# A change to a kernel

A Trainium2 kernel in raw Bass. Each change is traced through the code before it is run; then its result is given, and at the end why.

## The inputs

From the reference program:

~~~python
D_MODEL = 1024
BATCH = 1
SEQ = 512
DEPTH = 2
GROUP_WIDTH = D_MODEL // 4
N_GROUP_HEADS = 4
HEAD_DIM = GROUP_WIDTH // N_GROUP_HEADS
SC_KERNEL = 3
CF_KERNEL = 31
FFN_KERNEL = 3
MOBA_BLOCK = 256
MOBA_TOPK = 3
QUERY_BLOCK = 128
ROPE_THETA = 500000.0
ROPE_DIM = HEAD_DIM // 4
MLA_Q_RANK = 3 * GROUP_WIDTH // 2
MLA_KV_RANK = GROUP_WIDTH // 2
MLA_NOPE_DIM = HEAD_DIM
MLA_ROPE_DIM = HEAD_DIM // 2
MLA_V_DIM = HEAD_DIM
D_FF = ((8 * D_MODEL // 3 + 127) // 128) * 128
EPS = 1e-6
NEG = -1e30
SC_COLS = 3 * GROUP_WIDTH
CF_COLS = 2 * GROUP_WIDTH
MOBA_COLS = 3 * GROUP_WIDTH
MLA_COLS = MLA_Q_RANK + MLA_KV_RANK + MLA_ROPE_DIM
IN_COLS = SC_COLS + CF_COLS + MOBA_COLS + MLA_COLS
SPLITS = (SC_COLS, SC_COLS + CF_COLS, SC_COLS + CF_COLS + MOBA_COLS)
MIX_WIDTH = 4 * GROUP_WIDTH
kernel_name = "hybrid_parallel_conv_moba_mla_block"
_drawn_inputs = setup_inputs
def setup_inputs(seed: int = 0) -> dict:
    key = jax.random.key(seed)
    ks = jax.random.split(key, 20)
    f32 = jnp.float32
    def nrm(k, shape, scale):
        return jax.random.normal(k, shape, f32) * scale
    def gain(k, shape):
        return 1.0 + 0.02 * jax.random.normal(k, shape, f32)
    L = DEPTH
    return {
        "x": jax.random.normal(ks[0], (BATCH, SEQ, D_MODEL), f32),
        "norm_mix_pre": gain(ks[1], (L, D_MODEL)),
        "norm_mix_post": gain(ks[2], (L, D_MODEL)),
        "norm_ffn_pre": gain(ks[3], (L, D_MODEL)),
        "norm_ffn_post": gain(ks[4], (L, D_MODEL)),
        "w_in": nrm(ks[5], (L, D_MODEL, IN_COLS), D_MODEL ** -0.5),
        "conv_a": nrm(ks[6], (L, SC_KERNEL, GROUP_WIDTH), SC_KERNEL ** -0.5),
        "conv_b": nrm(ks[7], (L, CF_KERNEL, GROUP_WIDTH), CF_KERNEL ** -0.5),
        "conv_b_bias": nrm(ks[8], (L, GROUP_WIDTH), 0.01),
        "ln_b_gain": gain(ks[9], (L, GROUP_WIDTH)),
        "ln_b_bias": nrm(ks[10], (L, GROUP_WIDTH), 0.01),
        "mla_q_norm": gain(ks[11], (L, MLA_Q_RANK)),
        "mla_kv_norm": gain(ks[12], (L, MLA_KV_RANK)),
        "w_uq": nrm(ks[13], (L, MLA_Q_RANK, N_GROUP_HEADS * (MLA_NOPE_DIM + MLA_ROPE_DIM)), MLA_Q_RANK ** -0.5),
        "w_ukv": nrm(ks[14], (L, MLA_KV_RANK, N_GROUP_HEADS * (MLA_NOPE_DIM + MLA_V_DIM)), MLA_KV_RANK ** -0.5),
        "w_out": nrm(ks[15], (L, MIX_WIDTH, D_MODEL), MIX_WIDTH ** -0.5),
        "w_ffn_up": nrm(ks[16], (L, D_MODEL, 2 * D_FF), D_MODEL ** -0.5),
        "conv_ffn": nrm(ks[17], (L, FFN_KERNEL, 2 * D_FF), FFN_KERNEL ** -0.5),
        "w_ffn_down": nrm(ks[18], (L, D_FF, D_MODEL), D_FF ** -0.5),
    }
def setup_inputs(seed=0):
    import zlib
    import numpy as np
    out = dict(_drawn_inputs(seed))
    spreads = {}
    factors = {'norm_ffn_post': 3.274,
     'conv_b_bias': 4.33,
     'ln_b_gain': 10.462,
     'ln_b_bias': 35.045,
     'mla_q_norm': 8.0,
     'mla_kv_norm': 8.0}
    for name, (base, spread) in spreads.items():
        noise = np.random.default_rng([zlib.crc32(name.encode()), seed]).standard_normal(out[name].shape)
        drawn = base * np.exp(spread * noise) if base else spread * noise
        out[name] = __import__('jax').numpy.asarray(drawn.astype(out[name].dtype))
    for name, factor in factors.items():
        out[name] = (out[name] * factor).astype(out[name].dtype)
    return out
~~~

## The kernel

This version passes the check below. Parts that the changes do not touch are left out, as marked.

~~~python
import concourse.bass as bass
from concourse import mybir
from contextlib import ExitStack
P = 128
T = 512
TC = T // P
D = 1024
KD = D // P
HALF = D // 2
DEPTH = 2
GW = 256
HEADS = 4
DH = 64
MLA_ROPE = 32
MLA_QK = DH + MLA_ROPE
Q_RANK, KV_RANK = 384, 128
D_FF = 2816
NF = D_FF // P
EPS = 1e-6
MASKED = -1e30
MOBA_SCALE = DH ** -0.5
MLA_SCALE = MLA_QK ** -0.5
CF_TAPS, SC_TAPS, FFN_TAPS = 31, 3, 3
SC0 = 0
CF0 = 3 * GW
MB0 = CF0 + 2 * GW
ML0 = MB0 + 3 * GW
KR0 = ML0 + Q_RANK + KV_RANK
SMALL = []
# ... lines 30 to 34 left out
NSMALL = _at
VC = {n: a for n, a, _ in SMALL}
VC["conv_ffn"] = NSMALL
NVEC = NSMALL + FFN_TAPS * 2 * NF
HALFROWS = NVEC // 2
W_IN_COLS = ([CF0 + GW, CF0, CF0 + GW + P, CF0 + P]
             + [MB0, MB0 + GW, MB0 + P, MB0 + GW + P]
             + [None, None]
             + [ML0 + Q_RANK, KR0 - DH]
             + [ML0, ML0 + P, ML0 + 2 * P]
             + [SC0 + 2 * GW, SC0, SC0 + GW, SC0 + 2 * GW + P, SC0 + P, SC0 + GW + P])
U_VAL = 8
U_KR = 11
U_UKV, U_UR, U_UQ = 21, 22, 23
U_OUT = 24
U_UP = U_OUT + 2 * KD
U_DOWN = U_UP + 2 * NF
NU = U_DOWN + 2 * NF
RAW, SPLIT = 3, 4
LEAD = 3
assert NU % SPLIT == 0
G_CF, G_QK, G_V, G_CKV, G_KR, G_CQ, G_SC = 0, 4, 8, 10, 11, 12, 15
G_MK, G_MV, G_MR, G_MQ, G_PV = 21, 23, 25, 26, 28
G_UP = 36
NG = G_UP + 2 * NF
STAT, SCORE0, PT_BANKS = 4, 5, (2, 3)
RING = (0, 1, 2, 3, 5, 6)
CF_BANK = 7
LATENT_BANKS = (5, 3, 6, 7, 0, 1, 2)
PV_BANKS = (0, 1, 7)
UP_BANKS = (4, 5, 6, 7)
MIX, FFN = 0, 1
def bank_of(g):
    if g < G_MK:
        return RING[g % len(RING)]
    if g < G_PV:
        return LATENT_BANKS[g - G_MK]
    if g < G_UP:
        return PV_BANKS[(g - G_PV) % 3]
    return UP_BANKS[(g - G_UP) % 4]
def bank_user(g):
    if bank_of(g) == CF_BANK:
        return None
    return max(u for u in range(g) if bank_of(u) == bank_of(g))
def y_bank(stage, c):
    return (4 + 2 * c) % 8 if stage == MIX else 2 * c
EVENTS = ["ckv", "cq", "ln"]
SQUARES = dict(ckv=1, cq=3, ln=2)
WIDTH = dict(ckv=KV_RANK, cq=Q_RANK, ln=GW)
NEV = len(EVENTS)
NSQ = sum(SQUARES.values())
NADD = NSQ - NEV
def squares_before(ev):
    return sum(SQUARES[e] for e in EVENTS[:EVENTS.index(ev)])
def adds_before(ev):
    return sum(SQUARES[e] - 1 for e in EVENTS[:EVENTS.index(ev)])
RMS_ORDER = [("y", 0), ("y", 1), ("x", 0), ("x", 1), ("y", 2), ("y", 3), ("x", 2), ("x", 3)]
def rms_no(l, stage, what, c):
    if l < 0:
        return c
    if (l, stage) == (DEPTH - 1, FFN):
        return TC + l * 16 + 8 + c
    return TC + l * 16 + stage * 8 + RMS_ORDER.index((what, c))
CF_VECTOR = {3: 2, 4: 1, 5: 1, 6: 1, 7: 1, 8: 4, 9: 4, 10: 4, 11: 2, 12: 4, 13: 4, 14: 3}
CF_SCALAR = {3: 1, **{g: 3 for g in range(4, 14)}}
assert sum(CF_VECTOR.values()) == CF_TAPS and sum(CF_SCALAR.values()) == CF_TAPS
N_ATT = 2 * HEADS * TC
NPROB = 3
TRAIL = 3
VALUES_AFTER = (3, 5, 6)
ATT_TAIL = TRAIL + 5
def hybrid_trunk_kernel(nc, inp, rope_tables, out):
# ... lines 107 to 109 left out
    ALU = mybir.AluOpType
    ACT = mybir.ActivationFunctionType
    def fp(ap):
        return ap.bitcast(f32)
    with ExitStack() as ctx:
        def sem(name):
            return ctx.enter_context(nc.semaphore(name))
        at = [-(-nc.sbuf_base // 32) * 32]
        def place(name, shape, dt, offset=None, width=4):
            size = width
            for n in shape[1:]:
                size *= n
            if offset is None:
                offset = at[0]
                at[0] += -(-size // 32) * 32
            return nc.alloc_sbuf_tensor_at(name, shape, dt, offset=offset)
        x = place("x", [P, TC, D], f32)
        xn = place("xn", [P, KD, 2, T], f32r)
        slots_at = at[0]
        hid = place("hid", [P, NF, 2, T], f32r)
        SLOT = 2 * T * 4
        raw = place("raw", [P, RAW, 8 * P], f32)
        wsp = place("wsp", [P, SPLIT, 2, 8 * P], f32r)
        ident = place("ident", [P, P], f32)
# ... lines 134 to 162 left out
        Y_SLOT = dict(a=0, b=2, c=4, d=6)
        QM, KM, VM, VL, CQN, CKVN, PT = 8, 10, 12, 14, 16, 19, 16
        def slot(n):
            return slots_at + n * SLOT
        vm = hid[:, VM:VM + 2, :, :].rearrange("p a b t -> p (a b t)").rearrange("p (s c d) -> p s c d", s=2, c=TC)
# ... lines 168 to 172 left out
        def pt_of(h, c, s):
            tile = pt_early if c < 2 else pt_late
            return tile[:, h % 2, s, 0:c + 1, (c % 2) * P:(c % 2 + 1) * P]
        cf_u = place("cf_u", [P, 2, T + CF_TAPS - 1], f32, slot(VL))
        sc_w = place("sc_w", [P, T], f32, slot(VL) + 5120)
        rot = place("rot", [P, 2, T], f32, slot(Y_SLOT["d"]))
        shuf = place("shuf", [P, T], f32, slot(Y_SLOT["d"] + 1))
        cf_th = place("cf_th", [P, 2, T], f32, slot(Y_SLOT["c"]))
        kr = place("kr", [P, 2, T], f32r, slot(Y_SLOT["c"] + 1))
        ml_rot = place("ml_rot", [P, T], f32, slot(Y_SLOT["d"]))
        ml_shuf = place("ml_shuf", [P, T], f32, slot(Y_SLOT["d"]) + 4 * T)
        ln_sq = place("ln_sq", [P, 2, T], f32, slot(Y_SLOT["d"] + 1))
        ml_rope = place("ml_rope", [P, 2, T], f32r, slot(Y_SLOT["d"] + 1))
        cf_tmp = place("cf_tmp", [P, 2, T], f32, slot(CQN + 2))
# ... lines 187 to 191 left out
        ps = ctx.enter_context(nc.psum_tensor("ps", [P, 8, T], f32))
        EV_BANK = dict(ckv=STAT, cq=STAT, ln=CF_BANK)
        EV_SQ = dict(ckv=sq, cq=sq, ln=ln_sq)
        EV_VAR = dict(ckv=var, cq=var, ln=ln_var)
        EV_RSTD = dict(ckv=rstd, cq=rstd, ln=ln_rstd)
# ... lines 197 to 202 left out
        hi_done = sem("hi_done")
# ... lines 204 to 215 left out
        group_done = sem("group_done")
# ... lines 217 to 246 left out
        vm_hi = sem("vm_hi")
        vm_ready = sem("vm_ready")
        vl_hi = sem("vl_hi")
        vl_ready = sem("vl_ready")
        lat_in = sem("lat_in")
        lat_norm = sem("lat_norm")
        lat_hi = sem("lat_hi")
        lat_ready = sem("lat_ready")
        kr_taken = sem("kr_taken")
        kr_done = sem("kr_done")
        kr_hi = sem("kr_hi")
        kr_lo = sem("kr_lo")
        kr_placed = sem("kr_placed")
        keys_moved = sem("keys_moved")
        queries_moved = sem("queries_moved")
# ... lines 262 to 280 left out
        tanh_done = sem("tanh_done")
        f_done = sem("f_done")
        f_hi = sem("f_hi")
        f_ready = sem("f_ready")
        stored = sem("stored")
        def weight_source(l, u):
            if u in (U_VAL, U_VAL + 1):
                r0 = (u - U_VAL) * 4 * P
                v = inp["w_in"][l, r0:r0 + 4 * P, MB0 + 2 * GW:MB0 + 3 * GW]
                return v.rearrange("(k p) n -> p k n", p=P), 4, 2 * P
            if u < U_UKV:
                n = P if u != U_KR else MLA_QK
                v = inp["w_in"][l, :, W_IN_COLS[u]:W_IN_COLS[u] + n]
                return v.rearrange("(k p) n -> p k n", p=P), KD, n
            if u == U_UKV:
                return inp["w_ukv"][l, :, :].rearrange("(k p) n -> p k n", p=P), 1, 2 * GW
            if u < U_OUT:
                c0, n = (GW, P) if u == U_UR else (0, GW)
                return inp["w_uq"][l, :, c0:c0 + n].rearrange("(k p) n -> p k n", p=P), 3, n
            if u < U_UP:
                k = (u - U_OUT) % KD
                return inp["w_out"][l, k * P:(k + 1) * P, :].rearrange("(k p) n -> p k n", p=P), 1, D
            if u < U_DOWN:
                j = u - U_UP
                c0 = (j % 2) * D_FF + (j // 2) * P
                return inp["w_ffn_up"][l, :, c0:c0 + P].rearrange("(k p) n -> p k n", p=P), KD, P
            k = (u - U_DOWN) % NF
            return inp["w_ffn_down"][l, k * P:(k + 1) * P, :].rearrange("(k p) n -> p k n", p=P), 1, D
        def unit_shape(u):
            if u in (U_VAL, U_VAL + 1):
                return 4, 2 * P
            if u == U_KR:
                return KD, MLA_QK
            if u == U_UKV:
                return 1, 2 * GW
            if u in (U_UR, U_UQ):
                return 3, P if u == U_UR else GW
            return (KD, P) if u < U_OUT or U_UP <= u < U_DOWN else (1, D)
        ROWS = 2 * (KD - 1) + 2 * (NF - 1)
        def released(l, u):
            if u < U_UKV:
                return group_done, l * NG + (u + 1 if u != U_VAL else u + 2)
            if u < U_OUT:
                return group_done, l * NG + (G_MR, G_MQ, G_PV)[u - U_UKV]
            if u < U_UP:
                half, k = divmod(u - U_OUT, KD)
                if k == KD - 1:
                    return y_done, l * 2 * TC + 2 * half + 2
                return row_done, l * ROWS + half * (KD - 1) + k + 1
            if u < U_DOWN:
                return group_done, l * NG + G_UP + u - U_UP + 1
            half, k = divmod(u - U_DOWN, NF)
            if k == NF - 1:
                return y_done, l * 2 * TC + TC + 2 * half + 2
            return row_done, l * ROWS + 2 * (KD - 1) + half * (NF - 1) + k + 1
        def weights(u):
            nk, n = unit_shape(u)
            return wsp[:, u % SPLIT, :, 0:nk * n].rearrange("p s (k n) -> p s k n", n=n)
        def split_hi(act, l, u):
            l, u = l + u // NU, u % NU
            if l == DEPTH:
                return
            nk, n = unit_shape(u)
            r, turn = (l * NU + u) % RAW, (l * NU + u) // RAW
            act.wait_ge(raw_in[r], 16 * (turn + 1))
            if l * NU + u >= SPLIT:
                s, count = released(*divmod(l * NU + u - SPLIT, NU))
                act.wait_ge(s, count)
            act.activation(wsp[:, u % SPLIT, 0, 0:nk * n], raw[:, r, 0:nk * n], ACT.Copy).then_inc(hi_done, 1)
        def split_lo(eng, l, u):
            l, u = l + u // NU, u % NU
            if l == DEPTH:
                return
            nk, n = unit_shape(u)
            eng.wait_ge(hi_done, l * NU + u + 1)
            eng.tensor_tensor(wsp[:, u % SPLIT, 1, 0:nk * n], raw[:, (l * NU + u) % RAW, 0:nk * n],
                              fp(wsp[:, u % SPLIT, 0, 0:nk * n]), ALU.subtract).then_inc(lo_done, 1)
        def col(l, name, c=0):
            a = VC[name] + c
            return vec_all[:, l, a:a + 1]
        def xn_at(c, q, s):
            return xn[:, 4 * q:4 * q + 4, s, c * P:(c + 1) * P]
        def xt_at(stage, c, q):
            return ps[:, y_bank(stage, c) + q, :].rearrange("p (k t) -> p k t", t=P)
        def norm_no(l, stage):
            return 2 * l + stage + 1
        block = ctx.enter_context(nc.Block())
        @block.sync
        def _(sp):
            x_v = inp["x"][0, :, :].rearrange("(c p) f -> p c f", p=P)
            def load_x(c):
                sp.dma_start(x[:, c, :], x_v[:, c, :]).then_inc(x_in[c], 16)
            def load(l, u):
                if l * NU + u >= RAW:
                    sp.wait_ge(lo_done, l * NU + u - RAW + 1)
                src, nk, n = weight_source(l, u)
                r = (l * NU + u) % RAW
                dst = raw[:, r, 0:nk * n].rearrange("p (k n) -> p k n", n=n)
                sp.dma_start(dst, src).then_inc(raw_in[r], 16)
            def load_gain(stage, i, name, l):
                sp.dma_start(gains[stage][:, i, :], inp[name][l, :].partition_broadcast(P)).then_inc(gain_in, 16)
            def place_heads(l):
                sp.wait_ge(group_done, l * NG + G_MK)
                sp.wait_ge(kr_lo, l + 1)
                for h in (1, 3):
                    sp.dma_start(fp(ml_k[h][DH:MLA_QK, :, :]), fp(kr[DH:MLA_QK, :, :])).then_inc(kr_placed, 16)
                sp.wait_ge(kn_ready, l * 2 + 2)
                for h in (1, 3):
                    sp.dma_start(fp(ml_k[h][0:DH, :, :]), fp(ml_k[h - 1][DH:P, :, :])).then_inc(keys_moved, 16)
                sp.wait_ge(qn_ready, l * 2 + 2)
                for h in (1, 3):
                    sp.dma_start(fp(ml_q[h][0:DH, :, :]), fp(ml_q[h - 1][DH:P, :, :])).then_inc(queries_moved, 16)
                sp.wait_ge(keys_moved, (l + 1) * 32)
                for h in (0, 2):
                    sp.dma_start(fp(ml_k[h][DH:MLA_QK, :, :]), fp(kr[DH:MLA_QK, :, :])).then_inc(kr_placed, 16)
                sp.wait_ge(rope_ready, l + 1)
                sp.wait_ge(queries_moved, (l + 1) * 32)
# ... lines 398 to 431 left out
        def _(pe):
            def product(dst, a, b, start, stop):
                pe.matmul(dst, a[0], b[0], start=start, stop=False, skip_group_check=True)
                pe.matmul(dst, a[0], b[1], start=False, stop=False, skip_group_check=True)
                return pe.matmul(dst, a[1], b[0], start=False, stop=stop, skip_group_check=True)
            def pair(tile, rows_=slice(0, P)):
                return tile[rows_, 0, :], tile[rows_, 1, :]
            def weights_ready(l, u):
                pe.wait_ge(lo_done, l * NU + u + 1)
            def dense(u, bank, rhs, m=P, c0=0, cols=slice(0, T), ks=None):
                w = weights(u)
                nk = len(rhs)
                for k in ks or range(nk):
                    last = product(ps[0:m, bank, cols], (w[:, 0, k, c0:c0 + m], w[:, 1, k, c0:c0 + m]), rhs[k],
                                   k == 0, k == nk - 1)
                return last
            x_pairs = [pair(xn[:, k]) for k in range(KD)]
            def bank_free(l, g):
                if g < G_QK:
                    s, count = (cf_tanh if g % 2 == 0 else glu_done), l * 2 + g // 2 + 1
                elif g < G_V:
                    s, count = qk_taken, l * 4 + g - G_QK + 1
                elif g < G_CKV:
                    s, count = vm_ready, l * 2 + g - G_V + 1
                elif g == G_CKV:
                    s, count = lat_in, l * 4 + 1
                elif g == G_KR:
                    s, count = kr_taken, l + 1
                elif g < G_SC:
                    s, count = lat_in, l * 4 + g - G_CQ + 2
                elif g < G_MK:
                    c, kind = divmod(g - G_SC, 3)
                    s, count = (sc_gate, sc_prod, sc_val)[kind], l * 2 + c + 1
                elif g < G_MV:
                    s, count = kn_ready, l * 2 + g - G_MK + 1
                elif g < G_MR:
                    s, count = vl_ready, l * 2 + g - G_MV + 1
                elif g == G_MR:
                    s, count = q_taken, l + 1
                elif g < G_PV:
                    s, count = qn_ready, l * 2 + g - G_MQ + 1
                elif g < G_UP:
                    s, count = pv_ready, l * 2 * HEADS + g - G_PV + 1
                else:
                    s, count = taps_done, l * 2 * NF + g - G_UP + 1
                pe.wait_ge(s, count)
            def bank_taken_over(l, g):
                user = bank_user(g)
                if user is not None:
                    bank_free(l, user)
            def transposes_x(n, stage, c):
                pe.wait_ge(xs_done, n * TC + c + 1)
                for q in range(2):
                    for i in range(4):
                        k = 4 * q + i
                        last = pe.transpose(xt_at(stage, c, q)[:, i, :], xs[:, c % 2, k * P:(k + 1) * P], ident[:, :])
                    last.then_inc(xt_done, 1)
            def first_groups(l, n, stage, u0, g0):
                for half in range(2):
                    cols = slice(half * 2 * P, (half + 1) * 2 * P)
                    pe.wait_ge(xl_done, n * 2 * TC + 4 * half + 4)
                    for j in range(4):
                        weights_ready(l, u0 + j)
                        last = dense(u0 + j, bank_of(g0 + j), [(a[:, cols], b[:, cols]) for a, b in x_pairs], cols=cols)
                        if half:
                            last.then_inc(group_done, 1)
                        elif j >= 2:
                            if n == 0:
                                pe.wait_ge(vec_set, DEPTH)
                            transposes_x(n, stage, j)
            def row_product(l, u, k, nk, stage, half):
                weights_ready(l, u)
                w = weights(u)
# ... lines 505 to 514 left out
            def stat(ev, l):
                n = SQUARES[ev]
                if n > 1:
                    pe.wait_ge(add_done, l * NADD + adds_before(ev) + n - 1)
                else:
                    pe.wait_ge(sq_done, l * NSQ + squares_before(ev) + n)
                if ev == "cq":
                    pe.wait_ge(lat_norm, l * 4 + 1)
                elif ev == "ln":
                    pe.wait_ge(cf_cent, l * 2 + 2)
                for c in range(TC):
                    last = pe.matmul(ps[:, EV_BANK[ev], c:c + 1], EV_SQ[ev][:, 0, c * P:(c + 1) * P], ones[:, 0:1],
                                     start=True, stop=True)
                last.then_inc(stat_done, 1)
            def spread(ev, l):
                pe.wait_ge(rstd_done, l * NEV + EVENTS.index(ev) + 1)
                for c in range(TC):
                    last = pe.matmul(ps[:, EV_BANK[ev], c * P:(c + 1) * P], EV_RSTD[ev][:, c:c + 1].to_broadcast([P, P]),
                                     ident[:, :], start=True, stop=True)
                last.then_inc(spread_done, 1)
# ... lines 535 to 540 left out
                last.then_inc(vt_done, 1)
            transposes_x(0, FFN, 0)
            transposes_x(0, FFN, 1)
            for l in range(DEPTH):
                first_groups(l, 2 * l, FFN, 0, 0)
                for g in range(4, G_MK):
                    if g >= len(RING):
                        bank_taken_over(l, g)
                    if g in (G_V, G_V + 1):
                        weights_ready(l, U_VAL + 1)
                        for h in range(2):
                            c = 2 * (g - G_V) + h
                            for k in range(KD):
                                w = weights(U_VAL + k // 4)
                                xk = [xn[:, k, s, c * P:(c + 1) * P] for s in range(2)]
                                last = product(ps[:, bank_of(g), h * GW:(h + 1) * GW], xk,
                                               (w[:, 0, k % 4, :], w[:, 1, k % 4, :]), k == 0, k == KD - 1)
                    else:
                        weights_ready(l, g)
                        if g == 18:
                            dense(g, bank_of(g), x_pairs, ks=range(KD // 2))
                            stat("ln", l)
                            last = dense(g, bank_of(g), x_pairs, ks=range(KD // 2, KD))
                        else:
                            last = dense(g, bank_of(g), x_pairs, m=MLA_QK if g == G_KR else P)
                    last.then_inc(group_done, 1)
                    if g == 13:
                        stat("ckv", l)
                    if g == 16:
                        spread("ckv", l)
                        pe.wait_ge(cf_conv, l + 1)
                        pe.wait_ge(cf_sum, (l + 1) * (CF_TAPS - 1))
                        for c in range(2):
# ... lines 574 to 582 left out
                for i in range(2):
                    g = G_MK + i
                    bank_taken_over(l, g)
                    dense(U_UKV, bank_of(g), [pair(hid[:, CKVN])], c0=i * P).then_inc(group_done, 1)
                wkv = weights(U_UKV)
                for half in range(2):
# ... lines 589 to 592 left out
                    for j in range(2):
                        c = 2 * half + j
                        last = product(ps[:, bank_of(g), j * GW:(j + 1) * GW],
                                       [hid[:, CKVN, s, c * P:(c + 1) * P] for s in range(2)],
                                       [wkv[:, s, 0, GW:2 * GW] for s in range(2)], True, True)
                    last.then_inc(group_done, 1)
                pe.wait_ge(lat_ready, l * 4 + 4)
                latents = [pair(hid[:, CQN + j]) for j in range(3)]
# ... lines 601 to 630 left out
                def transposes(t):
                    c = t % TC
                    pe.wait_ge(prob_done, l * N_ATT + t + 1)
                    if t >= 2:
                        pe.wait_ge(pt_ready, l * N_ATT + t - 1)
                    else:
                        bank_free(l, (G_MQ + 1, G_MK + 1)[t])
                    for kc in range(c + 1):
                        last = pe.transpose(ps[:, PT_BANKS[t % 2], kc * P:(kc + 1) * P],
                                            prob[:, t % NPROB, kc * P:(kc + 1) * P], ident[:, :])
                    last.then_inc(pt_done, 1)
# ... lines 642 to 659 left out
                def keep_clock():
                    pe.matmul(ps[:, STAT, :], hid[:, QM, 0, 0:P], hid[:, KM, 0, :], start=True, stop=True,
                              skip_group_check=True)
# ... lines 663 to 712 left out
            def sums(ev, l):
                for k in range(1, SQUARES[ev]):
                    pool.wait_ge(sq_done, l * NSQ + squares_before(ev) + k + 1)
                    if k > 1:
                        pool.wait_ge(add_done, l * NADD + adds_before(ev) + k - 1)
                    tile = EV_SQ[ev]
                    pool.tensor_tensor(tile[:, 0, :], tile[:, 0, :], tile[:, 1, :], ALU.add).then_inc(add_done, 1)
            def rsqrt(ev, l):
                pool.wait_ge(var_done, l * NEV + EVENTS.index(ev) + 1)
                pool.tensor_tensor(EV_RSTD[ev][:, :], EV_VAR[ev][:, :], power[:, :], ALU.pow).then_inc(rstd_done, 1)
            def token_rsqrt(n):
                i = n % 16
                pool.wait_ge(rms_var, n + 1)
                pool.tensor_tensor(rms_r[:, i:i + 1], rms_v[:, i:i + 1], power[:, 0:1], ALU.pow).then_inc(rms_rstd, 1)
# ... lines 727 to 763 left out
        def _(dve):
            class Steps:
                n = 0
                def mark(self, ins):
                    ins.then_inc(v_step, 1)
                    self.n += 1
                def wait(self):
                    dve.wait_ge(v_step, self.n)
            st = Steps()
            def own(s, count):
                dve.wait_ge(s, count)
            def group_ready(g, l):
                dve.wait_ge(group_done, l * NG + g + 1)
            def token_var(n):
                i = n % 16
                dve.wait_ge(ssq_done, n + 1)
                dve.tensor_scalar(rms_v[:, i:i + 1], ssq[:, i:i + 1], 1.0 / D, EPS, ALU.mult, ALU.add)\
                   .then_inc(rms_var, 1)
            def token_scale(n):
                dve.wait_ge(rms_rstd, n + 1)
                return rms_r[:, n % 16:n % 16 + 1]
            def update(l, stage, c):
                n = l * 2 * TC + stage * TC + c
                r = token_scale(rms_no(l, stage, "y", c))
                b = y_bank(stage, c)
                if n:
                    own(x_done, n)
                dve.scalar_tensor_tensor(yt[:, :, :], ps[:, b:b + 2, :], r,
                                         gains[stage][:, 0, :].rearrange("p (b f) -> p b f", f=HALF),
                                         ALU.mult, ALU.mult).then_inc(yt_done, 1)
                own(yt_done, n + 1)
                dve.tensor_tensor(x[:, c, :], x[:, c, :], yt[:, :, :].rearrange("p b f -> p (b f)"), ALU.add)\
                   .then_inc(x_done, 1)
            def normed(l, stage, c):
                n = norm_no(l, stage)
                r = token_scale(rms_no(l, stage, "x", c))
                if n * TC + c >= 2:
                    dve.wait_ge(xt_done, (n * TC + c - 2) * 2 + 2)
                dve.scalar_tensor_tensor(xs[:, c % 2, :], x[:, c, :], r, gains[stage][:, 1, :], ALU.mult, ALU.mult)\
                   .then_inc(xs_done, 1)
            def normed_lo(l, stage, c):
                n = norm_no(l, stage)
                for q in range(2):
                    dve.wait_ge(xh_done, (n * TC + c) * 2 + q + 1)
                    dve.tensor_tensor(xn_at(c, q, 1), xt_at(stage, c, q), fp(xn_at(c, q, 0)), ALU.subtract)\
                       .then_inc(xl_done, 1)
            def vectors(l):
                dve.wait_ge(vt_done, l + 1)
                st.mark(dve.tensor_copy(vec_all[:, l, :], ps[:, 5 + l, 0:NVEC]))
                st.wait()
                a = VC["conv_b"]
                dve.tensor_scalar(vec_all[:, l, a:a + 2 * CF_TAPS], ps[:, 5 + l, a:a + 2 * CF_TAPS], 0.5, None,
                                  ALU.mult).then_inc(vec_set, 1)
            def start(c):
                return rms_no(-1, FFN, "x", c)
# ... lines 819 to 837 left out
            def event_var(ev, l):
                dve.wait_ge(stat_done, l * NEV + EVENTS.index(ev) + 1)
                dve.tensor_scalar(EV_VAR[ev][:, :], ps[:, EV_BANK[ev], 0:TC], 1.0 / WIDTH[ev], EPS, ALU.mult, ALU.add)\
                   .then_inc(var_done, 1)
            def scale_ready(ev, l):
                dve.wait_ge(spread_done, l * NEV + EVENTS.index(ev) + 1)
            for l in range(DEPTH):
                own(vec_set, l + 1)
                dve.memset(cf_u[:, :, 0:CF_TAPS - 1], 0.0)
                st.mark(dve.memset(sc_u[:, 0:SC_TAPS - 1], 0.0))
                def rotate(e, shuf_, table, half, rows_, g, taken, count):
                    mask = [(j + half) % (2 * half) if j < 2 * half else j for j in range(32)]
                    src = ps[rows_, bank_of(g), :]
                    dve.tensor_tensor(e, src, table[rows_, 0, :], ALU.mult)
                    dve.stream_shuffle(shuf_, src, mask).then_inc(taken, 1)
                    own(taken, count)
                    st.mark(dve.tensor_tensor(shuf_, shuf_, table[rows_, 1, :], ALU.mult))
                    st.wait()
                    return dve.tensor_tensor(e, e, shuf_, ALU.add)
                def rot_lo(n):
                    dve.wait_ge(rot_hi, l * 5 + n + 1)
                    dst, e = hid[:, (QM, KM, QM + 1, KM + 1)[n]], rot[:, n % 2, :]
                    dve.tensor_tensor(dst[:, 1, :], e, fp(dst[:, 0, :]), ALU.subtract).then_inc(qk_ready, 1)
                def group_a_lo(c):
                    dve.wait_ge(y_hi, l * 4 + 3 * c + 1)
                    dst = hid[:, Y_SLOT["a"] + c]
                    dve.tensor_tensor(dst[:, 1, :], sc_w[:, :], fp(dst[:, 0, :]), ALU.subtract).then_inc(y_ready, 1)
                cf_j = 0
                for g in range(G_MK):
                    if g >= 1:
                        split_lo(dve, l, g + LEAD)
                    if g == G_V + 1:
                        rot_lo(3)
                    if G_V < g <= G_V + 2:
                        i = g - 1 - G_V
                        dve.wait_ge(vm_hi, l * 2 + i + 1)
                        dve.tensor_tensor(vm[:, 1, 2 * i:2 * i + 2, :],
                                          ps[:, bank_of(g - 1), :].rearrange("p (c d) -> p c d", c=2),
                                          fp(vm[:, 0, 2 * i:2 * i + 2, :]), ALU.subtract).then_inc(vm_ready, 1)
                    if g == G_KR + 2:
                        dve.wait_ge(kr_hi, l + 1)
                        dve.tensor_tensor(kr[DH:MLA_QK, 1, :], rot[DH:MLA_QK, 0, :], fp(kr[DH:MLA_QK, 0, :]),
                                          ALU.subtract).then_inc(kr_lo, 1)
                    if g in (14, 18):
                        event_var("ckv" if g == 14 else "cq", l)
                    if g == 17:
                        scale_ready("ckv", l)
                        dve.tensor_tensor(lat[:, 3, :], lat[:, 3, :], ps[:, STAT, :], ALU.mult).then_inc(lat_norm, 1)
                    if g == 18:
                        dve.wait_ge(lat_hi, l * 4 + 1)
# ... lines 888 to 1002 left out
                def head_rows(h):
                    return slice(DH * (h % 2), DH * (h % 2) + DH)
# ... lines 1005 to 1068 left out
                def taps(p, half):
                    j = 2 * p + half
                    cc = c_v if half else c_g
                    bank = bank_of(G_UP + j)
                    dve.wait_ge(tap_done, l * 2 * NF + j + 1)
                    st.mark(dve.scalar_tensor_tensor(cc[:, 1:T], ps[:, bank, 0:T - 1],
                                                     col(l, "conv_ffn", 2 * NF + half * NF + p), cc[:, 1:T],
                                                     ALU.mult, ALU.add))
                    st.wait()
                    dve.scalar_tensor_tensor(cc[:, 2:T], ps[:, bank, 0:T - 2], col(l, "conv_ffn", half * NF + p),
                                             cc[:, 2:T], ALU.mult, ALU.add).then_inc(taps_done, 1)
                def hidden_lo(p):
                    dve.wait_ge(f_hi, l * NF + p + 1)
                    dve.tensor_tensor(hid[:, p, 1, :], c_v[:, :], fp(hid[:, p, 0, :]), ALU.subtract)\
                       .then_inc(f_ready, 1)
# ... lines 1084 to 1136 left out
        def _(act):
# ... lines 1138 to 1141 left out
            def square_x(n, c):
                i = n % 16
                if n:
                    act.wait_ge(ssq_done, n)
                act.activation(junk[:, :], x[:, c, :], ACT.Square, accum_out=ssq[:, i:i + 1]).then_inc(ssq_done, 1)
            def square_y(l, stage, c):
                n = rms_no(l, stage, "y", c)
                i = n % 16
                b = y_bank(stage, c)
                act.wait_ge(ssq_done, n)
                act.wait_ge(y_done, l * 2 * TC + stage * TC + c + 1)
                act.activation(junk[:, :].rearrange("p (b f) -> p b f", f=HALF), ps[:, b:b + 2, :], ACT.Square,
                               accum_out=ssq[:, i:i + 1]).then_inc(ssq_done, 1)
            def square_new(l, stage, c):
                act.wait_ge(x_done, l * 2 * TC + stage * TC + c + 1)
                square_x(rms_no(l, stage, "x", c), c)
            def normed_hi(l, stage, c):
                n = norm_no(l, stage)
                for q in range(2):
                    act.wait_ge(xt_done, (n * TC + c) * 2 + q + 1)
                    act.activation(xn_at(c, q, 0), xt_at(stage, c, q), ACT.Copy).then_inc(xh_done, 1)
            def square(ev, k, src, l):
                if k == 0:
                    if ev != "ln" and (l or EVENTS.index(ev)):
                        act.wait_ge(stat_done, l * NEV + EVENTS.index(ev))
                elif k >= 2:
                    act.wait_ge(add_done, l * NADD + adds_before(ev) + k - 1)
                act.activation(EV_SQ[ev][:, min(k, 1), :], src, ACT.Square).then_inc(sq_done, 1)
            def group_ready(g, l):
                act.wait_ge(group_done, l * NG + g + 1)
# ... lines 1172 to 1186 left out
            for l in range(DEPTH):
                act.wait_ge(vec_set, l + 1)
                def rot_hi_part(n):
                    act.wait_ge(rot_done, l * 5 + n + 1)
                    if n < 4:
                        dst, e = hid[:, (QM, KM, QM + 1, KM + 1)[n]], rot[:, n % 2, :]
                    else:
                        dst, e = ml_rope, ml_rot[:, :]
                    act.activation(dst[:, 0, :], e, ACT.Copy).then_inc(rot_hi, 1)
                def group_a_hi(c):
                    act.wait_ge(sc_val, l * 2 + c + 1)
                    act.activation(hid[:, Y_SLOT["a"] + c, 0, :], sc_w[:, :], ACT.Copy).then_inc(y_hi, 1)
                def latent(j, g):
                    group_ready(g, l)
                    act.activation(lat[:, j, :], ps[:, bank_of(g), :], ACT.Copy).then_inc(lat_in, 1)
                cf_j = 0
                for g in range(G_MK):
# ... lines 1204 to 1208 left out
                        act.activation(rot[:, c, :], ps[:, bank_of(g), :], ACT.Tanh, scale=0.5).then_inc(cf_tanh, 1)
                    if G_QK < g <= G_V:
                        rot_hi_part(g - 1 - G_QK)
                    if G_V < g <= G_V + 2:
                        i = g - 1 - G_V
                        group_ready(g - 1, l)
                        act.activation(vm[:, 0, 2 * i:2 * i + 2, :],
                                       ps[:, bank_of(g - 1), :].rearrange("p (c d) -> p c d", c=2),
                                       ACT.Copy).then_inc(vm_hi, 1)
                    for _ in range(CF_SCALAR.get(g, 0)):
                        j, cf_j = cf_j, cf_j + 1
                        if j == 0:
                            act.wait_ge(glu_done, l * 2 + 2)
                            act.activation(cf_out[:, 1, :], cf_u[:, 1, 0:T], ACT.Identity, scale=col(l, "conv_b", 1),
                                           bias=col(l, "conv_b_bias", 1)).then_inc(cf_prod, 1)
# ... lines 1224 to 1227 left out
                                       scale=col(l, "conv_b", 2 * j + 1)).then_inc(cf_prod, 1)
                    if g == G_KR + 1:
                        act.wait_ge(kr_done, l + 1)
                        act.activation(kr[DH:MLA_QK, 0, :], rot[DH:MLA_QK, 0, :], ACT.Copy).then_inc(kr_hi, 1)
                    if g == 11:
                        latent(3, G_CKV)
                    if g in (13, 14, 15):
                        latent(g - 13, g - 1)
                    if g == 12:
                        act.wait_ge(lat_in, l * 4 + 1)
                        square("ckv", 0, lat[:, 3, :], l)
                    if g == 17:
                        act.wait_ge(lat_norm, l * 4 + 1)
                        act.activation(hid[:, CKVN, 0, :], lat[:, 3, :], ACT.Copy, scale=col(l, "mla_kv_norm"))\
                           .then_inc(lat_hi, 1)
                    if g == 16:
                        act.wait_ge(lat_in, l * 4 + 4)
                        for j in range(3):
                            square("cq", j, lat[:, j, :], l)
# ... lines 1247 to 1338 left out
                def first_tap(p, half):
                    j = 2 * p + half
                    group_ready(G_UP + j, l)
                    if p:
                        act.wait_ge(f_ready if half else f_done, l * NF + p)
                    act.activation((c_v if half else c_g)[:, :], ps[:, bank_of(G_UP + j), :], ACT.Copy,
                                   scale=col(l, "conv_ffn", 4 * NF + half * NF + p)).then_inc(tap_done, 1)
                def hidden_hi(p):
                    act.wait_ge(f_done, l * NF + p + 1)
                    act.activation(hid[:, p, 0, :], c_v[:, :], ACT.Copy).then_inc(f_hi, 1)
# ... lines 1349 to 1383 left out
_WEIGHTS = ["x", "w_in", "w_uq", "w_ukv", "w_out", "w_ffn_up", "w_ffn_down",
            "norm_mix_pre", "norm_mix_post", "norm_ffn_pre", "norm_ffn_post"]
ROPE_THETA = 500000.0
def rope_table(dim, first, period, np):
    half = dim // 2
    inv = (1.0 / (np.float32(ROPE_THETA) ** (np.arange(0, dim, 2, dtype=np.float32) / np.float32(dim))))
    ang = np.arange(T, dtype=np.float32)[:, None] * inv.astype(np.float32)[None, :]
    table = np.zeros((2, P, T), np.float32)
    table[0] = 1.0
    for p0 in range(first, P, period):
        for j in range(dim):
            table[0, p0 + j] = np.cos(ang[:, j % half])
            table[1, p0 + j] = np.sin(ang[:, j % half]) * np.float32(-1.0 if j < half else 1.0)
    return table
def kernel(**inputs):
# ... lines 1399 to 1403 left out
    def dram(name, a):
        arrays[name] = a
        return nc.dram_tensor(name, a.shape, mybir.dt.from_np(a.dtype), kind="ExternalInput").ap()
    heads = {"w_uq": np.asarray(inputs["w_uq"]).reshape(DEPTH, Q_RANK, HEADS, MLA_QK),
             "w_ukv": np.asarray(inputs["w_ukv"]).reshape(DEPTH, KV_RANK, HEADS, 2 * DH)}
    by_part = {name: np.concatenate([w[..., 0:DH].reshape(DEPTH, w.shape[1], -1),
                                     w[..., DH:].reshape(DEPTH, w.shape[1], -1)], axis=2)
               for name, w in heads.items()}
    inp = {name: dram(f"in_{name}", np.ascontiguousarray(by_part.get(name, inputs[name]))) for name in _WEIGHTS}
    inp["vectors"] = dram("in_vectors", np.concatenate(
        [np.asarray(inputs[name]).reshape(DEPTH, -1, P) for name in [n for n, _, _ in SMALL] + ["conv_ffn"]], axis=1))
    tables = [dram("rope_moba", rope_table(DH // 4, 0, DH, np)),
              dram("rope_mla", rope_table(MLA_ROPE, 0, MLA_ROPE, np))]
    out = nc.dram_tensor("out_x", (1, T, D), mybir.dt.float32, kind="ExternalOutput").ap()
    hybrid_trunk_kernel(nc, inp, tables, out)
    r = run_bass_kernel_spmd(nc, [arrays], core_ids=[0])
    return r.results[0]["out_x"]
~~~

## The check

Each version is built for the chip and then run in the instruction-level simulator with its race detector on. The run must end, and the outputs must be finite and agree with the reference within bounds. A version can fail by a data race, a semaphore race, a deadlock, NaN or inf, wrong values, a read of memory that it has not written, or a refusal by the build. The simulator fills memory that was never written with NaN and refuses most reads of bytes that still belong to an earlier tile. The race detector takes semaphore waits and drains, with what follows from them, as order. Queue order serves between TensorE's matmuls and transposes, except in the row-tile case below; on another engine it does not order a compute instruction's write after an earlier compute instruction's read, whatever the distance. It also counts as data races, when nothing orders them, two engines on one PSUM bank and 32-partition quadrant, reads included; two matmuls from different row tiles of one tiling mode into one bank and quadrant; and two Pool instructions in which different Q7 cores both read or both write the same 16 partitions, the cores being counted from each operand's start partition. A wait on an engine's compute instruction covers its earlier compute instructions. Most reads of SBUF or PSUM bytes last written under another tensor's name are refused, padding included.

## Change 1, to the kernel above

~~~diff
--- before.py
+++ after.py
@@ -39,12 +39,13 @@
 HALFROWS = NVEC // 2
 W_IN_COLS = ([CF0 + GW, CF0, CF0 + GW + P, CF0 + P]
              + [MB0, MB0 + GW, MB0 + P, MB0 + GW + P]
-             + [None, None]
-             + [ML0 + Q_RANK, KR0 - DH]
+             + [None, None, None]
+             + [ML0 + Q_RANK]
              + [ML0, ML0 + P, ML0 + 2 * P]
              + [SC0 + 2 * GW, SC0, SC0 + GW, SC0 + 2 * GW + P, SC0 + P, SC0 + GW + P])
-U_VAL = 8
-U_KR = 11
+U_VAL, VAL_K = 8, (3, 3, 2)
+U_CKV, U_CQ = U_VAL + len(VAL_K), U_VAL + len(VAL_K) + 1
+VKR = GW + MLA_ROPE
 U_UKV, U_UR, U_UQ = 21, 22, 23
 U_OUT = 24
 U_UP = U_OUT + 2 * KD
@@ -53,18 +54,23 @@
 RAW, SPLIT = 3, 4
 LEAD = 3
 assert NU % SPLIT == 0
-G_CF, G_QK, G_V, G_CKV, G_KR, G_CQ, G_SC = 0, 4, 8, 10, 11, 12, 15
+G_CF, G_QK, G_V, G_CKV, G_KR, G_SC = 0, 4, 8, 10, 12, 15
+G_CQ = (11, 13, 14)
 G_MK, G_MV, G_MR, G_MQ, G_PV = 21, 23, 25, 26, 28
 G_UP = 36
 NG = G_UP + 2 * NF
 STAT, SCORE0, PT_BANKS = 4, 5, (2, 3)
 RING = (0, 1, 2, 3, 5, 6)
 CF_BANK = 7
+VAL_BANKS = (2, 3, STAT, 5)
+LATE_BANKS = {G_CKV: 6, G_CQ[0]: 0, G_KR: 3}
 LATENT_BANKS = (5, 3, 6, 7, 0, 1, 2)
 PV_BANKS = (0, 1, 7)
 UP_BANKS = (4, 5, 6, 7)
 MIX, FFN = 0, 1
 def bank_of(g):
+    if g in LATE_BANKS:
+        return LATE_BANKS[g]
     if g < G_MK:
         return RING[g % len(RING)]
     if g < G_PV:
@@ -72,10 +78,12 @@
     if g < G_UP:
         return PV_BANKS[(g - G_PV) % 3]
     return UP_BANKS[(g - G_UP) % 4]
-def bank_user(g):
-    if bank_of(g) == CF_BANK:
+def banks_of(g):
+    return VAL_BANKS[2 * (g - G_V):2 * (g - G_V) + 2] if g in (G_V, G_V + 1) else (bank_of(g),)
+def bank_user(g, bank):
+    if bank == CF_BANK:
         return None
-    return max(u for u in range(g) if bank_of(u) == bank_of(g))
+    return max((u for u in range(g) if bank in banks_of(u)), default=None)
 def y_bank(stage, c):
     return (4 + 2 * c) % 8 if stage == MIX else 2 * c
 EVENTS = ["ckv", "cq", "ln"]
@@ -177,6 +185,7 @@
         sc_w = place("sc_w", [P, T], f32, slot(VL) + 5120)
         rot = place("rot", [P, 2, T], f32, slot(Y_SLOT["d"]))
         shuf = place("shuf", [P, T], f32, slot(Y_SLOT["d"] + 1))
+        kr_tok = place("kr_tok", [P, TC, MLA_QK], f32, slot(21))
         cf_th = place("cf_th", [P, 2, T], f32, slot(Y_SLOT["c"]))
         kr = place("kr", [P, 2, T], f32r, slot(Y_SLOT["c"] + 1))
         ml_rot = place("ml_rot", [P, T], f32, slot(Y_SLOT["d"]))
@@ -252,6 +261,7 @@
         lat_norm = sem("lat_norm")
         lat_hi = sem("lat_hi")
         lat_ready = sem("lat_ready")
+        kr_copied = sem("kr_copied")
         kr_taken = sem("kr_taken")
         kr_done = sem("kr_done")
         kr_hi = sem("kr_hi")
@@ -284,14 +294,13 @@
         f_ready = sem("f_ready")
         stored = sem("stored")
         def weight_source(l, u):
-            if u in (U_VAL, U_VAL + 1):
-                r0 = (u - U_VAL) * 4 * P
-                v = inp["w_in"][l, r0:r0 + 4 * P, MB0 + 2 * GW:MB0 + 3 * GW]
-                return v.rearrange("(k p) n -> p k n", p=P), 4, 2 * P
+            if U_VAL <= u < U_CKV:
+                k0, nk = sum(VAL_K[:u - U_VAL]), VAL_K[u - U_VAL]
+                v = inp["w_vkr"][l, k0 * P:(k0 + nk) * P, :]
+                return v.rearrange("(k p) n -> p k n", p=P), nk, VKR
             if u < U_UKV:
-                n = P if u != U_KR else MLA_QK
-                v = inp["w_in"][l, :, W_IN_COLS[u]:W_IN_COLS[u] + n]
-                return v.rearrange("(k p) n -> p k n", p=P), KD, n
+                v = inp["w_in"][l, :, W_IN_COLS[u]:W_IN_COLS[u] + P]
+                return v.rearrange("(k p) n -> p k n", p=P), KD, P
             if u == U_UKV:
                 return inp["w_ukv"][l, :, :].rearrange("(k p) n -> p k n", p=P), 1, 2 * GW
             if u < U_OUT:
@@ -307,10 +316,8 @@
             k = (u - U_DOWN) % NF
             return inp["w_ffn_down"][l, k * P:(k + 1) * P, :].rearrange("(k p) n -> p k n", p=P), 1, D
         def unit_shape(u):
-            if u in (U_VAL, U_VAL + 1):
-                return 4, 2 * P
-            if u == U_KR:
-                return KD, MLA_QK
+            if U_VAL <= u < U_CKV:
+                return VAL_K[u - U_VAL], VKR
             if u == U_UKV:
                 return 1, 2 * GW
             if u in (U_UR, U_UQ):
@@ -319,7 +326,7 @@
         ROWS = 2 * (KD - 1) + 2 * (NF - 1)
         def released(l, u):
             if u < U_UKV:
-                return group_done, l * NG + (u + 1 if u != U_VAL else u + 2)
+                return group_done, l * NG + (G_CKV if U_VAL <= u < U_CKV else u if u <= U_CQ else u + 1)
             if u < U_OUT:
                 return group_done, l * NG + (G_MR, G_MQ, G_PV)[u - U_UKV]
             if u < U_UP:
@@ -362,6 +369,9 @@
             return xn[:, 4 * q:4 * q + 4, s, c * P:(c + 1) * P]
         def xt_at(stage, c, q):
             return ps[:, y_bank(stage, c) + q, :].rearrange("p (k t) -> p k t", t=P)
+        def val_at(i, c0, c1):
+            b = VAL_BANKS[2 * i]
+            return ps[:, b:b + 2, c0:c1]
         def norm_no(l, stage):
             return 2 * l + stage + 1
         block = ctx.enter_context(nc.Block())
@@ -458,7 +468,7 @@
                 elif g == G_KR:
                     s, count = kr_taken, l + 1
                 elif g < G_SC:
-                    s, count = lat_in, l * 4 + g - G_CQ + 2
+                    s, count = lat_in, l * 4 + G_CQ.index(g) + 2
                 elif g < G_MK:
                     c, kind = divmod(g - G_SC, 3)
                     s, count = (sc_gate, sc_prod, sc_val)[kind], l * 2 + c + 1
@@ -475,8 +485,8 @@
                 else:
                     s, count = taps_done, l * 2 * NF + g - G_UP + 1
                 pe.wait_ge(s, count)
-            def bank_taken_over(l, g):
-                user = bank_user(g)
+            def bank_taken_over(l, g, bank=None):
+                user = bank_user(g, bank_of(g) if bank is None else bank)
                 if user is not None:
                     bank_free(l, user)
             def transposes_x(n, stage, c):
@@ -518,7 +528,9 @@
                     pe.wait_ge(add_done, l * NADD + adds_before(ev) + n - 1)
                 else:
                     pe.wait_ge(sq_done, l * NSQ + squares_before(ev) + n)
-                if ev == "cq":
+                if ev == "ckv":
+                    bank_free(l, G_V + 1)
+                elif ev == "cq":
                     pe.wait_ge(lat_norm, l * 4 + 1)
                 elif ev == "ln":
                     pe.wait_ge(cf_cent, l * 2 + 2)
@@ -544,27 +556,33 @@
             for l in range(DEPTH):
                 first_groups(l, 2 * l, FFN, 0, 0)
                 for g in range(4, G_MK):
-                    if g >= len(RING):
+                    if g in (G_V, G_V + 1):
+                        for c, bank in zip((2 * (g - G_V), 2 * (g - G_V) + 1), banks_of(g)):
+                            bank_taken_over(l, g, bank)
+                            for k in range(KD):
+                                if k % 3 == 0:
+                                    weights_ready(l, U_VAL + k // 3)
+                                w = weights(U_VAL + k // 3)
+                                xk = [xn[:, k, s, c * P:(c + 1) * P] for s in range(2)]
+                                last = product(ps[:, bank, 0:VKR], xk,
+                                               (w[:, 0, k % 3, :], w[:, 1, k % 3, :]), k == 0, k == KD - 1)
+                    elif g == G_KR:
                         bank_taken_over(l, g)
-                    if g in (G_V, G_V + 1):
-                        weights_ready(l, U_VAL + 1)
-                        for h in range(2):
-                            c = 2 * (g - G_V) + h
-                            for k in range(KD):
-                                w = weights(U_VAL + k // 4)
-                                xk = [xn[:, k, s, c * P:(c + 1) * P] for s in range(2)]
-                                last = product(ps[:, bank_of(g), h * GW:(h + 1) * GW], xk,
-                                               (w[:, 0, k % 4, :], w[:, 1, k % 4, :]), k == 0, k == KD - 1)
+                        pe.wait_ge(kr_copied, l * 2 + 2)
+                        for c in range(TC):
+                            last = pe.transpose(ps[0:MLA_QK, bank_of(g), c * P:(c + 1) * P], kr_tok[:, c, :], ident[:, :])
                     else:
-                        weights_ready(l, g)
+                        bank_taken_over(l, g)
+                        u = g + 1 if g in (G_CKV, G_CQ[0]) else g
+                        weights_ready(l, u)
                         if g == 18:
                             dense(g, bank_of(g), x_pairs, ks=range(KD // 2))
                             stat("ln", l)
                             last = dense(g, bank_of(g), x_pairs, ks=range(KD // 2, KD))
                         else:
-                            last = dense(g, bank_of(g), x_pairs, m=MLA_QK if g == G_KR else P)
+                            last = dense(u, bank_of(g), x_pairs)
                     last.then_inc(group_done, 1)
-                    if g == 13:
+                    if g == 14:
                         stat("ckv", l)
                     if g == 16:
                         spread("ckv", l)
@@ -871,8 +889,7 @@
                     if G_V < g <= G_V + 2:
                         i = g - 1 - G_V
                         dve.wait_ge(vm_hi, l * 2 + i + 1)
-                        dve.tensor_tensor(vm[:, 1, 2 * i:2 * i + 2, :],
-                                          ps[:, bank_of(g - 1), :].rearrange("p (c d) -> p c d", c=2),
+                        dve.tensor_tensor(vm[:, 1, 2 * i:2 * i + 2, :], val_at(i, 0, GW),
                                           fp(vm[:, 0, 2 * i:2 * i + 2, :]), ALU.subtract).then_inc(vm_ready, 1)
                     if g == G_KR + 2:
                         dve.wait_ge(kr_hi, l + 1)
@@ -1212,9 +1229,9 @@
                     if G_V < g <= G_V + 2:
                         i = g - 1 - G_V
                         group_ready(g - 1, l)
-                        act.activation(vm[:, 0, 2 * i:2 * i + 2, :],
-                                       ps[:, bank_of(g - 1), :].rearrange("p (c d) -> p c d", c=2),
-                                       ACT.Copy).then_inc(vm_hi, 1)
+                        act.activation(kr_tok[:, 2 * i:2 * i + 2, :], val_at(i, VKR - MLA_QK, VKR), ACT.Copy)\
+                           .then_inc(kr_copied, 1)
+                        act.activation(vm[:, 0, 2 * i:2 * i + 2, :], val_at(i, 0, GW), ACT.Copy).then_inc(vm_hi, 1)
                     for _ in range(CF_SCALAR.get(g, 0)):
                         j, cf_j = cf_j, cf_j + 1
                         if j == 0:
@@ -1231,8 +1248,8 @@
                         act.activation(kr[DH:MLA_QK, 0, :], rot[DH:MLA_QK, 0, :], ACT.Copy).then_inc(kr_hi, 1)
                     if g == 11:
                         latent(3, G_CKV)
-                    if g in (13, 14, 15):
-                        latent(g - 13, g - 1)
+                    if g - 1 in G_CQ:
+                        latent(G_CQ.index(g - 1), g - 1)
                     if g == 12:
                         act.wait_ge(lat_in, l * 4 + 1)
                         square("ckv", 0, lat[:, 3, :], l)
@@ -1410,6 +1427,9 @@
                                      w[..., DH:].reshape(DEPTH, w.shape[1], -1)], axis=2)
                for name, w in heads.items()}
     inp = {name: dram(f"in_{name}", np.ascontiguousarray(by_part.get(name, inputs[name]))) for name in _WEIGHTS}
+    w_in = np.asarray(inputs["w_in"])
+    inp["w_vkr"] = dram("in_w_vkr", np.concatenate([w_in[:, :, MB0 + 2 * GW:MB0 + 3 * GW],
+                                                    w_in[:, :, KR0:KR0 + MLA_ROPE]], axis=2))
     inp["vectors"] = dram("in_vectors", np.concatenate(
         [np.asarray(inputs[name]).reshape(DEPTH, -1, P) for name in [n for n, _, _ in SMALL] + ["conv_ffn"]], axis=1))
     tables = [dram("rope_moba", rope_table(DH // 4, 0, DH, np)),
~~~

### Trace

1. The hunks in order.
- Constants: value units become three (8, 9, 10 with 3, 3, 2 k-tiles), ckv is unit 11, cq0 is unit 12, and `VKR` = 288.
- Groups: `G_KR` = 12, `G_CQ` = (11, 13, 14), with new `VAL_BANKS` and `LATE_BANKS`.
- `bank_of`, `banks_of`, `bank_user`: which bank serves a group, and its last user.
- `kr_tok` in slot 21; semaphore `kr_copied`.
- `weight_source`, `unit_shape`: shapes of units 8 to 12.
- `released`: the `group_done` count that frees a `wsp` slot.
- `val_at`: two adjacent PSUM banks.
- PE: `bank_free` for cq, `bank_taken_over` with a bank, `stat("ckv")` waits for group 9 and moves to g == 14. The value loop is rewritten, and group 12 becomes transposes.
- DVE and ACT: `vm` read through `val_at`; ACT also writes `kr_tok`; latent timing.
- Host: `w_vkr`.

2. Unit columns. `W_IN_COLS` has 4+4+3+1+3+6 = 21 entries. Index 11 is ML0+Q_RANK (ckv), 12 to 14 are the cq tiles, and 15 starts SC. Units 8 to 10 never reach the list, because `U_VAL <= u < U_CKV` catches them. Row starts are 0, 3 and 6 tiles, and 3·288 = 864 fits 1024. The indices agree.

3. Key-rope columns. `w_vkr` holds V in 0..255 and the rope key in 256..287. `val_at(i, 192, 288)` copies 64 value columns and 32 rope columns, so the transpose puts the rope key on partitions 64..95. That is where `kr[DH:MLA_QK]` is produced. The host array is (2, 1024, 288), and the product writes 288 fp32, inside one bank.

4. Are PSUM banks free in time?
- g=8: banks 2 and 3, users groups 2 and 3, waited through `cf_tanh` and `glu_done`.
- g=9: bank 4 has no user in the range, so there is no wait. Its earlier content is the transposes of c = 2, and half 1 of `first_groups` waits for `xl_done` 4+4 = 8, all four c. Bank 5's user is group 4, `qk_taken`.
- g=10: bank 6, group 5. g=11: bank 0, group 6. g=12: bank 3, group 8 through `vm_ready` 1. g=13: bank 1, group 7. g=14: bank 2, group 8.
- g=15: bank 3, group 12 through `kr_taken`. g=16: bank 5, group 9. g=17: bank 6, group 10. g=18: bank 0, group 11.
- `stat("ckv")` in bank 4 waits for `bank_free(l, G_V + 1)`, so `vm_ready` 2.
Each has its wait.

5. Is `vm_ready` enough when ACT also reads the bank for `kr_tok`? ACT issues the `kr_tok` copy and then the `vm` copy; DVE waits for `vm_hi`, whose wait covers ACT's earlier instruction, and then signals `vm_ready`. The order holds through that chain.

6. `kr_tok`. Size is 4·96·4 = 1536 bytes inside a 4096-byte slot. ACT writes all TC rows in two copies, and PE reads after `kr_copied` l·2+2. The name is written before it is read. `CQN + 2` is slot 18 and CKVN is slot 19; other tenants of slot 21 may be in lines left out (168 to 172, 187 to 191), so nothing is claimed about them. The transpose has fp32 input and fp32 output into PSUM partitions 0..95, which is legal.

7. Can the pipeline deadlock? PE group 8 needs unit 10, whose lo half DVE makes at g=7. Unit 12 reuses unit 8's slot and waits for `group_done` 10, after groups 8 and 9. Those groups need only units 8 to 10 and banks 2 to 5, so they finish. Group 10 uses unit 11 in slot 3, after unit 7. Group 12 waits for ACT's second `kr_tok` copy, which needs group 9 only. No cycle appears in the printed lines.

8. `released`, worked by value. Slots are u % 4, and unit v waits for the release of v−4. The expression parses as `G_CKV if U_VAL <= u < U_CKV else (u if u <= U_CQ else u + 1)`.
- u = 8, 9, 10: count 10, groups 8 and 9 complete. Right.
- u = 11 (group 10): 11. Right. u = 12 (group 11): 12. Right.
- u = 13 (group 13): 14. Right. u = 20: 21. Right.
- u = 0 to 7 also satisfy `u <= U_CQ`, so the count is u. Group u completes only when `group_done` reaches u+1. The removed line gave u+1 there. Does the missing one matter?

9. Take v = 8 in layer 0, slot 0. `split_hi` waits for `raw_in[2]` and for `group_done >= 4`, then ACT writes `wsp[:, 0, 0, 0:864]`. Count 4 says groups 0 to 3 are done. PE's group 4 reads `weights(4)`, the same slot 0, in all its products, and signals 5 only at its end. The old wait was 5.

10. Does another wait cover it? The load of unit 8 waits for `lo_done` 6, DVE's split of unit 5, which needs nothing from group 4. ACT's printed waits at g=4 are for convolution taps, starting with `glu_done` l·2+2, which stands on group 3. `rot_hi_part(0)`, which would imply group 4, sits at g=5 below the left-out lines 1204 to 1208. The ACT `split_hi` calls are not printed, but DVE runs `split_lo(dve, l, g + LEAD)` at the head of g=5 for unit 8. If ACT keeps the same pace, its write comes before any wait on group 4.

11. Other trips. v = 5 at g=2 overwrites unit 1 with count 1, while group 1's second-half products may still run; ACT knows at most group 0 from its tanh. v = 11 at g=8 overwrites unit 7 with count 7, group 6 only; at g=7 ACT has seen `rot_done` for group 6, not group 7. v = 4 may be shielded by the tanh of group 0. An incidental shield for all eight would need ACT to wait on group u before each split, which the printed placement of rotations does not give. Layer 1 repeats it with 80 added to the counts. For the lo half, `split_lo` itself waits only for `hi_done`, but for unit 8 DVE's own rotation of group 4 may come first.

12. Weighing. Banks, shapes, the new transposes and the releases for units 8 to 20 hold. The firm defect is the release count for units 0 to 7, one group short, so ACT writes weight slots that TensorE may still be reading. Nothing printed orders the pair, so a data race on `wsp` in SBUF is the expected first report, as early as units 5 to 8 of layer 0. Wrong values could follow from it but would come later. The one uncertainty is the unseen place of ACT's splits.

Verdict before the run: it fails with a data race (chance of passing: 6 in 100).

### Result

The version failed with a data race.

~~~text
RaceCondition: Single-core race (core 0)
WRITE(wsp_53) without proper synchronization with prior op READ(wsp_53) which is PE instruction #158, but this WRITE is only synchronized with PE instructions through #156.
Prior Instruction I-849 :  PE Matmult out=[dt.float32@ps_set+768:[[4096, 128], [1, 256]]] in=[dt.float32r@xn_50_set+768:[[8192, 128], [1, 256]], dt.float32r@wsp_53_set+2048:[[8192, 128], [1, 128]]] start_tensor_calc=False stop_tensor_calc=False tile_size=(128, 128) tile_position=(0, 0) 
Current Instruction I-10232 : ACT Activation wait:S[group_done]>=1 out=[dt.float32r@wsp_53_set+2048:[[8192, 128], [1, 1024]]] in=[dt.float32@raw_52_set+2048:[[3072, 128], [1, 1024]], 0, 1, 0] func=ActivationFunctionType.Copy  update:S[hi_done]++1
~~~

## Trying a fix

Steps 8 and 11 found it: the ACT write of `wsp_53_set+2048` is unit 5's split with `group_done` >= 1, and PE #158 is group 1's second-half read of unit 1. `released` must give `u + 1` for units 0 to 7; the later counts hold.

~~~diff
--- before.py
+++ after.py
@@ -327,5 +327,5 @@
         def released(l, u):
             if u < U_UKV:
-                return group_done, l * NG + (G_CKV if U_VAL <= u < U_CKV else u if u <= U_CQ else u + 1)
+                return group_done, l * NG + (G_CKV if U_VAL <= u < U_CKV else u if U_CKV <= u <= U_CQ else u + 1)
             if u < U_OUT:
                 return group_done, l * NG + (G_MR, G_MQ, G_PV)[u - U_UKV]
~~~

Units 4 to 11 now wait for the whole group that read their slot, as before the change, while units 12 to 16 keep counts 10, 10, 10, 11 and 12. Group 8 needs unit 10, whose release is count 7, so no cycle arises. The remaining risk is a fault that the first one hid, chiefly another tenant of slot 21 beside `kr_tok` or the unprinted rotation of group 12. Chance of passing: 84 in 100.

The patched version passed the check.

The pass confirms that the release counts of units 0 to 7 were the fault: with `u + 1` back for units 0 to 7 the race is gone, and neither slot 21 nor a deadlock hid behind it in the simulator; the patched version was not run on a chip. The patch cures the fault. It gives up only the too-early overlap of ACT's split with the last reader, and keeps the regrouping whole.

## Why change 1 failed

The deciding rule is in the code: unless another wait already orders the writer after the last reader, the count that frees a slot must be no lower than the one that its last reader signals, and for units 0 to 7 that reader is group u, which signals u+1 at its last product. Before the change, `u + 1` supplied it for units 0 to 7. The Trainium skill's architecture overview says engines run in parallel and synchronise only through semaphores, so a chip could overwrite weights still being read (not run).

The trace in hindsight. The forecast before the run was right, and by the real cause. Steps 8 and 11 decided it. One detail of step 10 is false: it puts the `glu_done` l·2+2 wait among ACT's waits at g=4, but `CF_SCALAR` gives g=3 one tap, so `j == 0` and that wait fall at g=3. The wait still stands on group 3 and says nothing of group 4, so the conclusion is untouched. Steps 10 and 11 leaned on the unprinted place of ACT's `split_hi` calls. The message settles this for unit 5; unit 8, worked in step 9, is likely but not named. The patched version settles the doubts about slot 21, the banks and deadlock for the simulator.

To carry over. When units and groups are renumbered so that only some are shifted by one, evaluate the buffer-release count for every unit, the unshifted ones included, and compare each with the semaphore value that its last reader signals.
